# A change to a kernel

A Trainium2 kernel in raw Bass. Each change is traced through the code before it is run; then its result is given, and at the end why.

## The inputs

From the reference program:

~~~python
D_MODEL = 2048
BATCH = 1
SEQ = 256
DEPTH = 1
D_MIX = D_MODEL
SB_HEAD_DIM = 64
SB_WIDTH = D_MIX // 4
SB_HEADS = SB_WIDTH // SB_HEAD_DIM
SSM_WIDTH = D_MIX // 4
SSM_GROUP_CH = 16
SSM_GROUPS = SSM_WIDTH // SSM_GROUP_CH
SSM_STATE = 64
DIFF_WIDTH = D_MIX - SB_WIDTH - SSM_WIDTH
DIFF_HEAD_DIM = 64
DIFF_V_DIM = 2 * DIFF_HEAD_DIM
DIFF_HEADS = DIFF_WIDTH // DIFF_V_DIM
IN_COLS = 3 * SB_WIDTH + SSM_WIDTH + 3 * DIFF_WIDTH
N_GROUPS = 4
EXPERTS_PER_GROUP = 8
N_EXPERTS = N_GROUPS * EXPERTS_PER_GROUP
TOP_K_IN_GROUP = 2
D_EXPERT = D_MODEL // 4
Q_BLOCK = 128
EPS = 1e-6
kernel_name = 'hybrid_sb_s5_diffattn_hmoe'
~~~

The reference program's inputs, by name, type and shape:

~~~text
x: float32 [1, 256, 2048]
norm_mix_g: float32 [1, 2048]
w_in: float32 [1, 2048, 5120]
sb_norm_g: float32 [1, 512]
ssm_lam_re: float32 [1, 32, 64]
ssm_lam_im: float32 [1, 32, 64]
ssm_b_re: float32 [1, 32, 64, 16]
ssm_b_im: float32 [1, 32, 64, 16]
ssm_c_re: float32 [1, 32, 16, 64]
ssm_c_im: float32 [1, 32, 16, 64]
ssm_d: float32 [1, 32, 16]
ssm_log_dt: float32 [1, 32]
ssm_w_glu: float32 [1, 512, 512]
ssm_b_glu: float32 [1, 512]
ssm_norm_g: float32 [1, 512]
diff_lq1: float32 [1, 64]
diff_lk1: float32 [1, 64]
diff_lq2: float32 [1, 64]
diff_lk2: float32 [1, 64]
diff_subln_g: float32 [1, 128]
w_out: float32 [1, 2048, 2048]
norm_ffn_g: float32 [1, 2048]
router_group_w: float32 [1, 2048, 4]
router_group_b: float32 [1, 4]
router_expert_w: float32 [1, 4, 2048, 8]
router_expert_b: float32 [1, 4, 8]
expert_w1: float32 [1, 32, 2048, 512]
expert_w3: float32 [1, 32, 2048, 512]
expert_w2: float32 [1, 32, 512, 2048]
final_norm_g: float32 [2048]
~~~

## The kernel

This version passes the check below. Parts that the changes do not touch are left out, as marked.

~~~python
import concourse.bass as bass
from concourse import mybir
from contextlib import ExitStack
import math
D = 2048
T = 256
P = 128
TB = T // P
DC = D // P
SBW = D // 4
SBH = SBW // 64
SSW = D // 4
# ... lines 13 to 16 left out
NG, EPG = 4, 8
NE = NG * EPG
DE = D // 4
EC = DE // P
# ... lines 21 to 25 left out
SLOTS_A = 2
# ... lines 27 to 35 stand in the diff
NB = len(BLOCKS)
OUT_UNITS = [[(8 * half + c, o) for c in range(8)] for o, half in ((0, 0), (1, 0))]
# ... lines 38 to 40 left out
UNITS_A = 2 * NB + len(OUT_UNITS)
# ... lines 42 to 57 left out
def build(nc, x, norm_mix_g, w_in, sb_norm_g, lam_re, lam_im, b_re, b_im, c_re, c_im, ssm_d, log_dt,
          w_glu, b_glu, ssm_norm_g, lq1, lk1, lq2, lk2, subln_g, w_out, norm_ffn_g,
          rg_w, rg_b, re_w, re_b, e_w1, e_w3, e_w2, final_g, out):
    F = mybir.dt.float32
    BF = mybir.dt.bfloat16
    I32 = mybir.dt.int32
    ALU = mybir.AluOpType
    ACT = mybir.ActivationFunctionType
    AX = mybir.AxisListType.X
    ds = bass.ds
    ctx = ExitStack()
    with ctx:
        def sb(name, shape, dt=F):
            return ctx.enter_context(nc.sbuf_tensor(name, shape, dt))
        def sem(name):
            return ctx.enter_context(nc.semaphore(name))
# ... lines 74 to 77 left out
        reg_t_at = -(-nc.sbuf_base // 32) * 32
        reg_t = sb("reg_t", [P, DC * T])
        reg_y_at = -(-nc.sbuf_base // 32) * 32
        reg_y = sb("reg_y", [P, DC * T])
        R = mybir.dt.float32r
        act_hi = nc.alloc_sbuf_tensor_at("act_hi", [P, DC, T], R, offset=reg_t_at)
        act_x = ring4[:, 2 * UW:3 * UW].rearrange("p (c t) -> p c t", t=T)
# ... lines 85 to 96 stand in the diff
            return (j + 4) % SLOTS_B
        def used(n_, k):
            return n_ * 6 + SLOTS_B + k
        def unit(s):
            return slot(s).rearrange("p (c n) -> p c n", n=512)
        def unit2(s):
            return slot(s).rearrange("p (c n) -> p c n", n=D)
        def v3(ap, b):
            return ap.rearrange("p (a b) -> p a b", b=b)
        xt = v3(reg_x[:, :], D)
# ... lines 107 to 139 left out
        ident = sb("ident", [P, P])
        ones = sb("ones", [P, P])
        tri_neg = sb("tri_neg", [P, P])
        ones_neg = sb("ones_neg", [P, P])
        ident_b = sb("ident_b", [P, P], BF)
# ... lines 145 to 151 left out
        iota_s = sb("iota_s", [P, SLOT])
# ... lines 153 to 164 left out
        lamv = sb("lamv", [P, 4, 64])
        lam_s = sb("lam_s", [P, 8])
        rmsc = sb("rmsc", [P, 16])
        dfc = sb("dfc", [P, 2, 16])
# ... lines 169 to 175 stand in the diff
        df_p1 = [at[r][:, P:3 * P] for r in range(2)]
        def out_bank(o, b):
            return (pj[b], pj[2 + b], at[2 + b], pj[b])[o]
        ring_in = [sem(f"ring_in{i}") for i in range(SLOTS_B)]
# ... lines 180 to 184 left out
        slot_free = sem("slot_free")
# ... lines 186 to 193 left out
        gr_in = sem("gr_in")
        x2_in = sem("x2_in")
        fg_in = sem("fg_in")
# ... lines 197 to 199 left out
        vchain = sem("vchain")
# ... lines 201 to 253 left out
        lam_exp = sem("lam_exp")
# ... lines 255 to 273 stand in the diff
        e_gev = sem("e_gev")
        e_gs = sem("e_gs")
        e_gsev = sem("e_gsev")
        e_st = sem("e_st")
        e_stev = sem("e_stev")
        e_a1 = sem("e_a1")
        e_a3 = sem("e_a3")
        e_hT = sem("e_hT")
        e_silu = sem("e_silu")
        e_h = sem("e_h")
# ... lines 284 to 286 left out
        e_acc = sem("e_acc")
        f_sq = sem("f_sq")
        f_rs = sem("f_rs")
# ... lines 290 to 335 stand in the diff
        x_v = x.rearrange("o (b p) d -> p (o b) d", p=P)
# ... lines 337 to 343 stand in the diff
                sp.dma_start(xt[:, b, :], x_v[:, b, :]).then_inc(x_in[b], 16)
            sp.dma_start(spar[:, 0, :], lam_re.rearrange("l (j h) n -> (l j) (h n)", h=2)).then_inc(lam_in, 16)
            sp.dma_start(spar[:, 1, :], lam_im.rearrange("l (j h) n -> (l j) (h n)", h=2)).then_inc(lam_in, 16)
            sp.dma_start(dt2[:, :], log_dt.rearrange("l (j h) -> (l j) h", h=2)).then_inc(lam_in, 16)
            sp.dma_start(prow[:, 0, :], norm_mix_g.rearrange("l (c p) -> (l c) p", p=P)).then_inc(par_in, 16)
            sp.dma_start(prow[:, 1, :], norm_ffn_g.rearrange("l (c p) -> (l c) p", p=P)).then_inc(par_in, 16)
            for i, r in enumerate((sb_norm_g, ssm_norm_g, b_glu)):
                sp.dma_start(prow[4 * i:4 * i + 4, 2, :], r.rearrange("l (c p) -> (l c) p", p=P)).then_inc(par_in, 16)
# ... lines 352 to 367 left out
            for n in range(UNITS_A):
                s = n % SLOTS_A
                if n < 2 * NB:
                    c0 = BLOCKS[n // 2][2]
                    src = w_in_u[:, 8 * (n % 2):8 * (n % 2) + 8, c0:c0 + 512]
                else:
                    (c0, o), (c1, o1) = OUT_UNITS[n - 2 * NB][0], OUT_UNITS[n - 2 * NB][-1]
                    src = w_out_u[:, c0:c1 + 1, 512 * o:512 * o1 + 512]
# ... lines 376 to 383 left out
                if n == 12:
                    sp.wait_ge(sy_used, ST)
                    for b in range(TB):
                        sp.dma_start(xt[:, b, :], x_v[:, b, :]).then_inc(x2_in, 16)
            def item(n_, e):
                for k in range(6):
                    s = slot_of(k)
                    sp.wait_ge(slot_free, n_ * 6 + k + 1)
# ... lines 392 to 404 stand in the diff
                sp.dma_start(out_v[:, k // 2, w], xt[:, k // 2, w]).then_inc(f_st, 16)
            sp.wait_ge(f_st, 16 * 2 * TB)
        @block.gpsimd
        def _(g):
            n = [0]
            def link(ins):
                n[0] += 1
                ins.then_inc(gchain, 1)
                g.wait_ge(gchain, n[0])
            G = nc.gpsimd
# ... lines 415 to 453 left out
            def x_low(chunks):
                for c in chunks:
                    g.wait_ge(row_used, R0 - DC + c + 1)
                    G.tensor_tensor(act_lo[:, c, :], act_x[:, c, :], act_hi[:, c, :], ALU.subtract).then_inc(x_lo, 1)
            g.wait_ge(x_hi, 1)
            x_low(range(0, 12))
# ... lines 460 to 475 stand in the diff
            cp = ACT.Copy
            half = D // 2
            a.wait_ge(x_in[0], 16)
            A.activation(xn[:, 0, :], xt[:, 0, :], ACT.Square, accum_out=rmsc[:, 0:1]).then_inc(xsum, 1)
            a.wait_ge(x_in[1], 16)
            A.activation(xn[:, 1, 0:half], xt[:, 1, 0:half], ACT.Square, accum_out=rmsc[:, 14:15]).then_inc(xsum, 1)
# ... lines 482 to 505 left out
            def evac(n_):
# ... lines 507 to 509 left out
                for k in range(2):
                    src = pj[2 * (n_ % 2) + k]
# ... lines 512 to 641 left out
            y_high(3)
# ... lines 643 to 651 stand in the diff
                    c = 2 * n_ + k
                    last = A.activation(h_T[:, c, :], pj[2 + n_ % 2][:, k * T:(k + 1) * T], cp, scale=g_ffn[:, c:c + 1])
                last.then_inc(tr_evac, 1)
            highs(rows_out(5))
# ... lines 656 to 723 stand in the diff
        @block.vector
        def _(v):
            V = nc.vector
            n = [0]
            def link(ins):
                n[0] += 1
                ins.then_inc(vchain, 1)
                v.wait_ge(vchain, n[0])
            MAGIC = 1.5 * 2.0 ** 23
            def exp_rows(dst, src, k, f, t, kint):
                link(V.tensor_scalar(dst, src, -87.0, 88.0, ALU.max, ALU.min))
                src = dst
# ... lines 736 to 747 left out
            half = D // 2
            V.scalar_tensor_tensor(xn[:, 1, half:], xt[:, 1, half:], 1.0, xt[:, 1, half:], ALU.mult, ALU.mult,
                                   accum_out=rmsc[:, 15:16]).then_inc(xsum, 1)
# ... lines 751 to 914 left out
            def df_max(h):
# ... lines 916 to 918 left out
                mx = dfc[:, h % 2, 8:12]
# ... lines 920 to 964 left out
                    y_low(2)
# ... lines 966 to 977 stand in the diff
                last = V.tensor_scalar(h_T[:, c, :], pj[3][:, k * T:(k + 1) * T], g_ffn[:, c:c + 1], None, ALU.mult)
            last.then_inc(tr_evac, 1)
            v.wait_ge(h_sq, 4)
# ... lines 981 to 986 stand in the diff
            v.wait_ge(rt_done, 1)
            v.wait_ge(rw_in, 16 * 7)
            for b in range(TB):
                last = V.scalar_tensor_tensor(lg[:, b, :], at[0][:, 36 * b:36 * b + 36], rmsc[:, 10 + b:11 + b], rbias[:, :],
                                              ALU.mult, ALU.add)
# ... lines 992 to 998 stand in the diff
                link(V.reduce_max(r_mx, r_tp[:, :, 0:w], axis=AX))
                link(V.tensor_tensor(dst, r_tp[:, :, 0:w], along(r_mx, w), ALU.is_equal))
            o4 = [P, TB, NG, EPG]
# ... lines 1002 to 1104 stand in the diff
            def v_down(n_, q):
# ... lines 1106 to 1111 left out
            def v_add(i_, ks):
                for k in ks:
                    b, c = k // 4, k % 4
# ... lines 1115 to 1157 stand in the diff
                v.wait_ge(f_sq, 2 * b + 1)
                link(V.reduce_sum(rmsc[:, 12 + b:13 + b], fin[:, 4 * b:4 * b + 4], axis=AX))
                V.tensor_scalar(rmsc[:, 2 + b:3 + b], rmsc[:, 12 + b:13 + b], 1.0 / D, EPS, ALU.mult, ALU.add).then_inc(f_rs, 1)
                v.wait_ge(f_sq, 2 * b + 2)
                V.reciprocal(rmsc[:, 6 + b:7 + b], rmsc[:, 4 + b:5 + b]).then_inc(f_rs, 1)
# ... lines 1163 to 1167 left out
        def _(pe):
            M = nc.tensor.matmul
# ... lines 1170 to 1457 left out
            pe.sem_inc(slot_free, 2)
# ... lines 1459 to 1464 stand in the diff
            M(at[1][:, NE:2 * NE], ones_b[:, :], selb[:, 0, :], start=False, stop=True)
            M(at[2][:, 0:NE], ones_b[:, :], selb[:, 0, :], start=True, stop=False)
            M(at[2][:, 0:NE], ones_b[:, :], selb[:, 1, :], start=False, stop=True).then_inc(rk_done, 1)
# ... lines 1468 to 1500 stand in the diff
                for half in halves:
                    s = landed(n_, 2 * m + half)
# ... lines 1503 to 1509 stand in the diff
                for m, (ready, src) in enumerate(((e_a1, a1), (e_a3, a3))):
                    pe.wait_ge(ready, n_ + 1)
                    for f in range(EC):
                        last = M(psb[2][:, 256 * m + 64 * f:256 * m + 64 * f + 64], src[:, f * P:(f + 1) * P], stack2[:, :],
                                 start=True, stop=True)
                last.then_inc(e_hT, 1)
            def down(n_):
                pe.wait_ge(e_h, n_ + 2)
                for half in range(2):
# ... lines 1519 to 1524 left out
                    last.then_inc(slot_free, 1)
            def combine(i_, ks):
                for k in ks:
                    b, c = k // 4, k % 4
                    w = slice(512 * c, 512 * c + 512)
                    if k >= 2:
# ... lines 1531 to 1586 stand in the diff
        'diff_lq2', 'diff_lk2', 'diff_subln_g', 'w_out', 'norm_ffn_g', 'router_group_w', 'router_group_b',
        'router_expert_w', 'router_expert_b', 'expert_w1', 'expert_w3', 'expert_w2', 'final_norm_g']
_OUTS = [((1, T, D), 'float32')]
# ... lines 1590 to 1607 left out
~~~

## The check

Each version is built for the chip and then run in the instruction-level simulator with its race detector on. The run must end, and the outputs must be finite and agree with the reference within bounds. A version can fail by a data race, a semaphore race, a deadlock, NaN or inf, wrong values, a read of memory that it has not written, or a refusal by the build. The simulator fills memory that was never written with NaN and refuses most reads of bytes that still belong to an earlier tile. The race detector takes semaphore waits and drains, with what follows from them, as order. Queue order serves between TensorE's matmuls and transposes, except in the row-tile case below; on another engine it does not order a compute instruction's write after an earlier compute instruction's read, whatever the distance. It also counts as data races, when nothing orders them, two engines on one PSUM bank and 32-partition quadrant, reads included; two matmuls from different row tiles of one tiling mode into one bank and quadrant; and two Pool instructions in which different Q7 cores both read or both write the same 16 partitions, the cores being counted from each operand's start partition. A wait on an engine's compute instruction covers its earlier compute instructions. Most reads of SBUF or PSUM bytes last written under another tensor's name are refused, padding included.

## Change 1, to the kernel above

~~~diff
--- before.py
+++ after.py
@@ -27,9 +27,13 @@
 SLOTS_B = 6
 SLOT = 64
 QE = P // SLOT
+QG = 4
+HG = QG // QE
 ITERS = NE // QE
+GROUPS = NE // QG
 PASSES = T // SLOT
 EXTRA = 8
+ITEMS = NE + EXTRA
 BLOCKS = ([("u", 0, 3 * SBW)] + [("sbq", 0, 0), ("sbk", 0, SBW), ("sbv", 0, 2 * SBW)]
           + [(k, i, 3 * SBW + SSW + o * (D - SBW - SSW) + 512 * i)
              for i in range(2) for o, k in enumerate(("dfq", "dfk", "dfv"))])
@@ -85,12 +89,17 @@
         act_lo = nc.alloc_sbuf_tensor_at("act_lo", [P, DC, T], R, offset=ring4_at + 4 * 2 * UW)
         w_hi = nc.alloc_sbuf_tensor_at("w_hi", [P, BUFS, 512], R, offset=ring4_at + 4 * 3 * UW)
         w_lo = nc.alloc_sbuf_tensor_at("w_lo", [P, BUFS, 512], R, offset=ring4_at + 4 * (3 * UW + BUFS * 512))
+        reg_s_at = -(-nc.sbuf_base // 32) * 32
         reg_s = sb("reg_s", [P, 4096])
         reg_d_at = -(-nc.sbuf_base // 32) * 32
         reg_d = sb("reg_d", [P, 8192])
         selT = nc.alloc_sbuf_tensor_at("selT", [P, T], R, offset=reg_y_at + 4 * 3584)
-        y_hi_t = nc.alloc_sbuf_tensor_at("y_hi_t", [P, D], R, offset=reg_d_at + 4 * 4096)
-        y_lo_t = nc.alloc_sbuf_tensor_at("y_lo_t", [P, D], R, offset=reg_d_at + 4 * 6144)
+        y_hi_t = nc.alloc_sbuf_tensor_at("y_hi_t", [P, D], R, offset=reg_t_at)
+        y_lo_t = nc.alloc_sbuf_tensor_at("y_lo_t", [P, D], R, offset=reg_t_at + 4 * 2048)
+        h_hi = nc.alloc_sbuf_tensor_at("h_hi", [P, TB, DC, P], R, offset=reg_d_at)
+        h_lo = nc.alloc_sbuf_tensor_at("h_lo", [P, TB, DC, P], R, offset=reg_d_at + 4 * 4096)
+        selS = nc.alloc_sbuf_tensor_at("selS", [P, TB, QG, SLOT], R, offset=reg_s_at + 4 * 3136)
+        ident_r = nc.alloc_sbuf_tensor_at("ident_r", [P, P], R, offset=reg_s_at + 4 * 3712)
         def slot(s):
             return ring4[:, s * UW:(s + 1) * UW] if s < 4 else reg_e[:, (s - 4) * UW:(s - 3) * UW]
         def slot_of(j):
@@ -169,7 +178,8 @@
         rw = sb("rw", [P, DC, 4 + NE])
         rbias = sb("rbias", [P, 4 + NE])
         g_rows = sb("g_rows", [P, DC])
-        g_slot = lamv[:, 3, 0:QE]
+        g_slot = lamv[:, 3, 0:2 * QG].rearrange("p (q k) -> p q k", k=2)
+        rg = lamv[:, 2, 0:4 * QG].rearrange("p (b q k) -> p b q k", b=2, k=2)
         psb = [ctx.enter_context(nc.psum_tensor(f"ps{i}", [P, 512], F)) for i in range(8)]
         pj, at = psb[0:4], psb[4:8]
         df_p0 = [at[r][:, 0:P] for r in range(2)]
@@ -255,19 +265,16 @@
         h_add = sem("h_add")
         h_sq = sem("h_sq")
         h_rs = sem("h_rs")
-        hn_s = sem("hn_s")
-        h_hi = sem("h_hi")
-        h_r1 = sem("h_r1")
-        h_r1_v = sem("h_r1_v")
-        h_mid = sem("h_mid")
-        h_lo = sem("h_lo")
-        h_lo_v = sem("h_lo_v")
         rt_done = sem("rt_done")
         rt_sel = sem("rt_sel")
         rt_m = sem("rt_m")
         rt_e = sem("rt_e")
         rk_done = sem("rk_done")
         rk_ready = sem("rk_ready")
+        hp_hi = sem("hp_hi")
+        hp_lo = sem("hp_lo")
+        id_r = sem("id_r")
+        e_in = sem("e_in")
         e_sel = sem("e_sel")
         e_selw = sem("e_selw")
         e_gath = sem("e_gath")
@@ -290,46 +297,42 @@
         f_out = sem("f_out")
         f_st = sem("f_st")
         block = ctx.enter_context(nc.Block())
-        hi = reg_t[:, 0:2048].bitcast(BF).rearrange("p (b d) -> p b d", d=D)
-        mid = reg_t[:, 2048:4096].bitcast(BF).rearrange("p (b d) -> p b d", d=D)
-        lo = reg_s[:, 0:2048].bitcast(BF).rearrange("p (b d) -> p b d", d=D)
         lg = v3(reg_s[:, 2048:2048 + 2 * 36], 36)
         sel = v3(reg_s[:, 2128:2128 + 2 * NE], NE)
         selb = reg_s[:, 2256:2256 + NE].bitcast(BF).rearrange("p (b e) -> p b e", e=NE)
-        x_cnt = reg_s[:, 2192:2192 + NE]
-        x_q = v3(reg_s[:, 2288:2288 + 2 * NE], NE)
+        x_p = v3(reg_s[:, 2288:2288 + 2 * NE], NE)
         rtmp = reg_s[:, 2352:2352 + 256]
-        posx = v3(reg_s[:, 2608:2608 + 2 * (NE + EXTRA)], NE + EXTRA)
-        gatx = v3(reg_s[:, 2688:2688 + 2 * (NE + EXTRA)], NE + EXTRA)
-        pos, gat = posx[:, :, 0:NE], gatx[:, :, 0:NE]
         x_n = reg_s[:, 2768:2768 + NE]
-        x_c = reg_s[:, 2800:2800 + NE]
-        x_e = reg_s[:, 2832:2832 + NE]
-        x_id = reg_s[:, 2864:2864 + EXTRA]
+        x_cc = reg_s[:, 2800:2800 + NE + 1]
+        x_c, x_e = x_cc[:, 0:NE], x_cc[:, 1:NE + 1]
         n_extra = reg_s[:, 2872:2873].bitcast(I32)
-        ids = reg_s[:, 2880:2880 + EXTRA].bitcast(I32)
-        x_in_e = v3(reg_s[:, 2900:2900 + EXTRA * NE], NE)
-        x_t = reg_s[:, 3156:3156 + 2 * EXTRA * NE].rearrange("p (b x e) -> p b x e", b=2, e=NE)
+        x_sum = v3(reg_s[:, 2874:2876], 1)
+        x_r = v3(reg_s[:, 2876:2880], 2)
+        x_g = v3(reg_s[:, 2880:2884], 2)
+        x_d = reg_s[:, 2888:2904].rearrange("p (b r q) -> p b r q", b=2, r=2)
+        x_m = reg_s[:, 2904:2920].rearrange("p (b r q) -> p b r q", b=2, r=2)
+        x_w = reg_s[:, 2608:2624].rearrange("p (b r q) -> p b r q", b=2, r=2)
+        ids = reg_s[:, 2920:2920 + ITEMS].bitcast(I32)
+        c_int = reg_s[:, 2960:2960 + NE].bitcast(I32)
+        x_id = reg_s[:, 2640:2640 + ITEMS]
+        iota_q = reg_s[:, 3840:3840 + QG * SLOT]
+        x_t = v3(reg_t[:, 2048:2048 + ITEMS * NE], NE)
         r_ = lambda o, w: v3(rtmp[:, o:o + 2 * w], w)
         r_gm, r_m1, r_m2, r_mx, r_gs, r_dn, r_w1, r_w2 = (r_(2 * i, 1) for i in range(8))
         r_tp, r_el, r_e1, r_e2, r_s8, r_g8, r_t8 = (r_(16 + 16 * i, EPG) for i in range(7))
         r_goh, r_xg, r_ex, r_desc = r_(128, NG), r_(136, 5), r_(146, 5), rtmp[:, 156:164]
         r_big = rtmp[:, 164:228].rearrange("p (b k e) -> p b k e", b=2, e=EPG)
-        xeT = v3(reg_y[:, 0:2048], P)
+        r_d1, r_d2, r_lt, r_dw = (r_(228 + 2 * i, 1) for i in range(4))
+        xeT = [v3(t[:, 0:2048], QG * SLOT) for t in (reg_y, reg_s)]
         a1 = reg_y[:, 2048:2560]
         a3 = reg_y[:, 2560:3072]
         hs = reg_y[:, 3072:3328]
         hT = v3(reg_y[:, 3328:3584], SLOT)
-        selS = reg_y[:, 3840:3968].bitcast(BF).rearrange("p (b q s) -> p b q s", b=2, q=QE)
-        selW = reg_s[:, 3840:4096].rearrange("p (b q s) -> p b q s", b=2, q=QE)
-        hn = v3(reg_d[:, 0:4096], D)
-        hr1 = v3(reg_d[:, 4096:8192], D)
-        def piece(t, u):
-            return t[:, u % 2, D // 2 * (u // 2):D // 2 * (u // 2) + D // 2].rearrange("p (c q) -> p c q", q=P)
-        def x_piece(u):
-            return xt[:, u % 2, :].rearrange("p (q c) -> p c q", c=DC)[:, 8 * (u // 2):8 * (u // 2) + 8, :]
-        fg = reg_d[:, 0:2048]
-        junk = (reg_d[:, 2048:4096], reg_y[:, 0:2048])
+        h_sq_t = reg_s[:, 0:2048].rearrange("p (k b n) -> p k b n", k=2, b=TB)
+        def h_columns(b, k):
+            return xt[:, b, 512 * k:512 * k + 512].rearrange("p (q c) -> p c q", c=DC)
+        fg = slot(slot_of(0))[:, 0:D]
+        junk = reg_y[:, 0:2048]
         fin = dfc[:, 0, 0:8]
         w_in_u = w_in.rearrange("l (c p) n -> p (l c) n", p=P)
         w_out_u = w_out.rearrange("l (c p) n -> p (l c) n", p=P)
@@ -337,7 +340,7 @@
         out_v = out.rearrange("o (b p) d -> p (o b) d", p=P)
         w1_v = e_w1.rearrange("l e (p h c) n -> p (l e) h c n", h=2, p=P)
         w3_v = e_w3.rearrange("l e (p h c) n -> p (l e) h c n", h=2, p=P)
-        w2_v = e_w2.rearrange("l e (h c p) n -> p (l e) h c n", h=2, p=P)
+        w2_v = e_w2.rearrange("l e (p h c) n -> p (l e) h c n", h=2, p=P)
         @block.sync
         def _(sp):
             for b in range(TB):
@@ -392,13 +395,12 @@
                     w = (w1_v, w3_v, w2_v)[k // 2]
                     src = w[:, ds(e, 1), k % 2, :, :]
                     sp.dma_start(unit(s) if k < 4 else unit2(s), src.rearrange("p e c n -> p (e c) n")).then_inc(ring_in[s], 16)
-            with sp.Fori(0, NE) as e:
-                item(e, e)
-            sp.wait_ge(rk_ready, 2)
-            extra = sp.value_load(n_extra[0:1, 0:1], min_val=0, max_val=EXTRA - 1)
-            with sp.If(extra > 0):
-                with sp.Fori(0, extra) as x_:
-                    item(x_ + NE, sp.value_load(ids[0:1, ds(x_, 1)], min_val=0, max_val=NE - 1))
+            item(0, 0)
+            sp.wait_ge(rk_ready, 1)
+            with sp.Fori(1, NE) as e:
+                item(sp.value_load(c_int[0:1, ds(e, 1)], min_val=1, max_val=ITEMS - 1), e)
+            sp.wait_ge(slot_free, (sp.value_load(n_extra[0:1, 0:1], min_val=0, max_val=EXTRA - 1) + NE) * 6 + 1)
+            sp.dma_start(fg, final_g.unsqueeze(0).broadcast_to([P, D])).then_inc(fg_in, 16)
             for k in range(2 * TB):
                 sp.wait_ge(f_out, k + 1)
                 w = slice(D // 2 * (k % 2), D // 2 * (k % 2) + D // 2)
@@ -460,16 +462,16 @@
             lows(R0)
             x_low(range(12, DC))
             lows(ROWS)
-            def h_rest(u):
-                g.wait_ge(h_hi, u + 1)
-                G.tensor_tensor(piece(hr1, u), piece(hn, u), piece(hi, u), ALU.subtract).then_inc(h_r1, 1)
-            def h_low(u):
-                g.wait_ge(h_mid, u + 1)
-                G.tensor_tensor(piece(lo, u), piece(hr1, u), piece(mid, u), ALU.subtract).then_inc(h_lo, 1)
-            for u in range(2):
-                h_rest(u)
-            h_low(1)
-            h_low(3)
+            def item_landed(e):
+                for k in range(6):
+                    s = slot_of(k)
+                    base = 16 * (UNITS_A // SLOTS_A) if s < SLOTS_A else 0
+                    g.wait_ge(ring_in[s], e * 16 + base + 16)
+                    g.sem_inc(e_in, 1)
+            item_landed(0)
+            g.wait_ge(rk_ready, 2)
+            with g.Fori(1, ITEMS) as i_:
+                item_landed(g.value_load(ids[0:1, ds(i_, 1)], min_val=0, max_val=NE - 1))
         @block.scalar
         def _(a):
             A = nc.scalar
@@ -643,9 +645,14 @@
             def h_squares(k):
                 a.wait_ge(h_add, TB * (k + 1))
                 w = slice(512 * k, 512 * k + 512)
+                if k >= 2:
+                    a.wait_ge(h_sq, k - 1)
                 for b in range(TB):
-                    last = A.activation(hr1[:, b, w], xt[:, b, w], ACT.Square, accum_out=fin[:, 4 * b + k:4 * b + k + 1])
+                    last = A.activation(h_sq_t[:, k % 2, b, :], xt[:, b, w], ACT.Square, accum_out=fin[:, 4 * b + k:4 * b + k + 1])
                 last.then_inc(h_sq, 1)
+            def h_high(k):
+                for b in range(TB):
+                    A.activation(h_hi[:, b, :, 32 * k:32 * k + 32], h_columns(b, k), cp).then_inc(hp_hi, 1)
             def h_evac(n_):
                 a.wait_ge(tr_done, DC // 2 + n_ + 1)
                 for k in range(2):
@@ -656,68 +663,64 @@
             h_squares(0)
             h_squares(1)
             highs(rows_out(6))
-            h_squares(2)
             h_evac(0)
             h_evac(1)
+            h_high(0)
             highs(rows_out(6) + 4)
+            h_squares(2)
             h_evac(2)
             h_evac(3)
+            h_high(1)
             highs(rows_out(7))
             h_evac(4)
             h_evac(5)
+            h_high(2)
             highs(rows_out(8))
             h_squares(3)
             h_evac(6)
+            h_high(3)
+            A.activation(ident_r[:, :], ident[:, :], cp).then_inc(id_r, 1)
             a.wait_ge(h_rs, 1)
             A.activation(rmsc[:, 4:6], rmsc[:, 2:4], ACT.Sqrt).then_inc(achain, 1)
-            a.wait_ge(h_rs, 2)
-            def h_high(u):
-                if u < 2:
-                    A.activation(piece(hn, u), x_piece(u), cp, scale=rmsc[:, 10 + u % 2:11 + u % 2]).then_inc(hn_s, 1)
-                A.activation(piece(hi, u), x_piece(u), cp, scale=rmsc[:, 10 + u % 2:11 + u % 2]).then_inc(h_hi, 1)
-            def h_middle(u):
-                a.wait_ge(h_r1 if u < 2 else h_r1_v, u % 2 + 1)
-                A.activation(piece(mid, u), piece(hr1, u), cp).then_inc(h_mid, 1)
-            for u in range(4):
-                h_high(u)
-            for u in range(4):
-                h_middle(u)
             a.wait_ge(rt_m, 1)
             A.activation(r_ex, r_xg, ACT.Exp).then_inc(rt_e, 1)
-            a.wait_ge(h_r1, 2)
-            a.dma_start(fg, final_g.unsqueeze(0).broadcast_to([P, D])).then_inc(fg_in, 16)
             def a_silu(n_):
                 a.wait_ge(e_hT, n_ + 1)
                 a.wait_ge(e_h, n_ + 1)
                 A.activation(hs, psb[2][:, 0:256], ACT.Silu).then_inc(e_silu, 1)
-            def a_up(n_):
+            def a_up(g_, n_, q):
                 a.wait_ge(slot_free, used(n_, 2))
                 a.wait_ge(e_hT, n_ + 1)
-                A.activation(a1, psb[0][:, :], cp).then_inc(e_a1, 1)
+                a.wait_ge(e_gsev, g_ + 1)
+                A.activation(v3(a1, P), psb[0][:, :].rearrange("p (q f) -> p f q", f=EC), cp,
+                             scale=g_slot[:, q, 0:1]).then_inc(e_a1, 1)
             def a_down(i_, n_, q):
                 a.wait_ge(slot_free, used(n_, 6))
                 a.wait_ge(e_comb, i_ * 8 + 1)
                 for k in range(4):
                     A.activation(y_hi_t[64 * q:64 * q + 64, 512 * k:512 * k + 512],
                                  psb[3 + k // 2][64 * (k % 2):64 * (k % 2) + 64, :], cp).then_inc(e_yhi, 1)
-            def a_items(i_, n0, nq):
+            def a_items(i_, g_, n0, h, nq):
                 for q in range(nq):
-                    a_up(n0 + q)
+                    a_up(g_, n0 + q, QE * h + q)
                     a.wait_ge(e_hT, n0 + q + 2)
                     a_silu(n0 + q)
                     a_down(i_, n0 + q, q)
-            with a.Fori(0, ITERS) as it:
-                a_items(it, it * QE, QE)
-            a.wait_ge(rk_ready, 2)
+            with a.Fori(0, GROUPS) as it:
+                for h in range(HG):
+                    a_items(it * HG + h, it, it * QG + QE * h, h, QE)
+            a.wait_ge(rk_ready, 1)
             extra = a.value_load(n_extra[0:1, 0:1], min_val=0, max_val=EXTRA - 1)
             with a.If(extra > 0):
                 with a.Fori(0, extra) as x_:
-                    a_items(x_ + ITERS, x_ + NE, 1)
+                    a_items(x_ + ITERS, x_ + GROUPS, x_ + NE, 0, 1)
             for b in range(TB):
+                if b:
+                    a.wait_ge(f_sq, 1)
                 for c in range(4):
                     a.wait_ge(e_acc, (extra + (ITERS - 1)) * 8 + 4 * b + c + 2)
                     w = slice(512 * c, 512 * c + 512)
-                    last = A.activation(junk[b][:, w], xt[:, b, w], ACT.Square, accum_out=fin[:, 4 * b + c:4 * b + c + 1])
+                    last = A.activation(junk[:, w], xt[:, b, w], ACT.Square, accum_out=fin[:, 4 * b + c:4 * b + c + 1])
                 last.then_inc(f_sq, 1)
                 a.wait_ge(f_rs, 2 * b + 1)
                 A.activation(rmsc[:, 4 + b:5 + b], rmsc[:, 2 + b:3 + b], ACT.Sqrt).then_inc(f_sq, 1)
@@ -966,12 +969,22 @@
             v.wait_ge(nrt, 4)
             df_norm(4, 4).then_inc(ny, 1)
             y_low(3)
+            V.memset(x_cc[:, 0:1], 0.0)
+            for k in range(QG):
+                V.tensor_scalar(iota_q[:, SLOT * k:SLOT * k + SLOT], iota_s[:, :], float(SLOT * k + 1), None, ALU.add)
+            def h_low(k):
+                v.wait_ge(hp_hi, TB * (k + 1))
+                for b in range(TB):
+                    V.tensor_tensor(h_lo[:, b, :, 32 * k:32 * k + 32], h_columns(b, k), h_hi[:, b, :, 32 * k:32 * k + 32],
+                                    ALU.subtract).then_inc(hp_lo, 1)
             v.wait_ge(x2_in, 16 * TB)
             for k in range(4):
                 v.wait_ge(row_used, rows_out((5, 5, 6, 8)[k]))
                 for b in range(TB):
                     w = slice(512 * k, 512 * k + 512)
                     V.tensor_tensor(xt[:, b, w], out_bank(k, b)[:, :], xt[:, b, w], ALU.add).then_inc(h_add, 1)
+                if k:
+                    h_low(k - 1)
             v.wait_ge(tr_done, DC)
             for k in range(2):
                 c = DC - 2 + k
@@ -981,6 +994,7 @@
             link(V.reduce_sum(rmsc[:, 8:10], v3(fin, 4), axis=AX))
             V.tensor_scalar(rmsc[:, 2:4], rmsc[:, 8:10], 1.0 / D, EPS, ALU.mult, ALU.add).then_inc(h_rs, 1)
             link(V.tensor_scalar(r_desc, iota_s[:, 0:EPG], -1.0, float(EPG), ALU.mult, ALU.add))
+            h_low(3)
             v.wait_ge(achain, 2)
             V.reciprocal(rmsc[:, 10:12], rmsc[:, 4:6]).then_inc(h_rs, 1)
             v.wait_ge(h_rs, 2)
@@ -992,7 +1006,7 @@
             link(last)
             def along(ap, w):
                 return ap.broadcast_to([P, TB, w])
-            def first_hit(dst, src, mx, w):
+            def first_hit(dst, src, mx, r_mx, w):
                 link(V.reduce_max(mx, src, axis=AX))
                 link(V.tensor_tensor(r_tp[:, :, 0:w], src, along(mx, w), ALU.is_ge))
                 link(V.tensor_tensor(r_tp[:, :, 0:w], r_tp[:, :, 0:w], r_desc[:, 0:w].unsqueeze(1).broadcast_to([P, TB, w]), ALU.mult))
@@ -1002,103 +1016,93 @@
             g4 = r_goh.unsqueeze(3).broadcast_to(o4)
             def by_group(ap):
                 return ap.unsqueeze(2).broadcast_to(o4)
-            first_hit(r_goh, lg[:, :, 0:NG], r_gm, NG)
+            first_hit(r_goh, lg[:, :, 0:NG], r_gm, r_mx, NG)
             V.tensor_tensor(r_xg[:, :, 0:NG], lg[:, :, 0:NG], along(r_gm, NG), ALU.subtract)
             link(V.tensor_tensor(r_big, lg[:, :, NG:].rearrange("p b (k e) -> p b k e", e=EPG), g4, ALU.mult))
             link(V.reduce_sum(r_el, r_big.rearrange("p b k e -> p b e k"), axis=AX))
-            first_hit(r_e1, r_el, r_m1, EPG)
+            first_hit(r_e1, r_el, r_m1, r_d1, EPG)
             link(V.scalar_tensor_tensor(r_el, r_e1, NEG, r_el, ALU.mult, ALU.add))
-            first_hit(r_e2, r_el, r_m2, EPG)
+            first_hit(r_e2, r_el, r_m2, r_d2, EPG)
             V.tensor_tensor(r_xg[:, :, NG:NG + 1], r_m2, r_m1, ALU.subtract).then_inc(rt_m, 1)
             link(V.tensor_tensor(r_s8, r_e1, r_e2, ALU.add))
-            sel4, gat4, selb4 = (t.rearrange("p b (k e) -> p b k e", e=EPG) for t in (sel, gat, selb))
+            sel4, selb4 = (t.rearrange("p b (k e) -> p b k e", e=EPG) for t in (sel, selb))
             V.tensor_tensor(selb4, by_group(r_s8), g4, ALU.mult).then_inc(rt_sel, 1)
             link(V.tensor_tensor(sel4, by_group(r_s8), g4, ALU.mult))
             v.wait_ge(rk_done, 1)
             rk = at[1][:, 0:2 * NE].rearrange("p (b e) -> p b e", e=NE)
-            V.tensor_copy(x_cnt, at[2][:, 0:NE])
-            link(V.scalar_tensor_tensor(pos, rk, 1.0, sel[:, :, :], ALU.add, ALU.mult))
-            V.tensor_scalar(pos, pos, 1.0, None, ALU.subtract).then_inc(rk_ready, 1)
-            v.wait_ge(rk_ready, 1)
-            def extra_items():
-                link(V.tensor_scalar(x_n, x_cnt, float(SLOT), None, ALU.is_gt))
-                for k in range(2, PASSES):
-                    link(V.scalar_tensor_tensor(x_n, x_cnt, float(SLOT * k), x_n, ALU.is_gt, ALU.add))
-                link(V.tensor_tensor_scan(x_e, ones[:, 0:NE], x_n, 0.0, ALU.mult, ALU.add))
-                link(V.tensor_tensor(x_c, x_e, x_n, ALU.subtract))
-                V.tensor_copy(n_extra, x_e[:, NE - 1:NE])
-                o8, o9 = [P, EXTRA, NE], [P, TB, EXTRA, NE]
-                c8, e8 = x_c.unsqueeze(1).broadcast_to(o8), x_e.unsqueeze(1).broadcast_to(o8)
-                i8 = iota_s[:, 0:EXTRA].unsqueeze(2).broadcast_to(o8)
-                V.tensor_tensor(x_in_e, i8, c8, ALU.is_ge)
-                link(V.tensor_tensor(x_t[:, 1], i8, e8, ALU.is_lt))
-                link(V.tensor_tensor(x_in_e, x_in_e, x_t[:, 1], ALU.mult))
-                link(V.tensor_tensor(x_t[:, 0], x_in_e, iota_s[:, 0:NE].unsqueeze(1).broadcast_to(o8), ALU.mult))
-                link(V.reduce_sum(x_id, x_t[:, 0], axis=AX))
-                V.tensor_copy(ids, x_id)
-                link(V.tensor_scalar(x_c, x_c, 1.0, float(SLOT), ALU.subtract, ALU.mult))
-                link(V.tensor_tensor(x_q[:, :, :], pos, x_c.unsqueeze(1).broadcast_to([P, TB, NE]), ALU.add))
-                x9 = x_in_e.unsqueeze(1).broadcast_to(o9)
-                link(V.tensor_tensor(x_t, x9, x_q.unsqueeze(2).broadcast_to(o9), ALU.mult))
-                link(V.reduce_sum(posx[:, :, NE:], x_t, axis=AX))
-                V.scalar_tensor_tensor(posx[:, :, NE:], iota_s[:, 0:EXTRA].unsqueeze(1).broadcast_to([P, TB, EXTRA]), -float(SLOT),
-                                       posx[:, :, NE:], ALU.mult, ALU.add)
-                link(V.tensor_tensor(x_t, x9, gat.unsqueeze(2).broadcast_to(o9), ALU.mult))
-                V.reduce_sum(gatx[:, :, NE:], x_t, axis=AX).then_inc(rk_ready, 1)
-                v.wait_ge(rk_ready, 2)
-            v.sem_inc(e_h, 1)
-            v.sem_inc(e_acc, 1)
-            v.wait_ge(gr_in, 16)
-            gfb = g_rows[:, :].unsqueeze(2).broadcast_to([P, DC, P])
-            def select_slots(i_, n0, nq):
-                ob3 = [P, nq, SLOT]
+            cnt = at[2][:, 0:NE]
+            link(V.tensor_scalar(x_n, cnt, float(SLOT), 1.0, ALU.is_gt, ALU.add))
+            for k in range(2, PASSES):
+                link(V.scalar_tensor_tensor(x_n, cnt, float(SLOT * k), x_n, ALU.is_gt, ALU.add))
+            link(V.tensor_tensor_scan(x_e, ones[:, 0:NE], x_n, 0.0, ALU.mult, ALU.add))
+            link(V.scalar_tensor_tensor(x_p, x_c.unsqueeze(1).broadcast_to([P, TB, NE]), float(SLOT), rk, ALU.mult, ALU.add))
+            link(V.scalar_tensor_tensor(x_p, x_p, 1.0, sel, ALU.add, ALU.mult))
+            V.reduce_max(x_r[:, :, 0:1], x_p, axis=AX)
+            link(V.reduce_sum(x_sum, x_p, axis=AX))
+            link(V.tensor_tensor(x_r[:, :, 1:2], x_sum, x_r[:, :, 0:1], ALU.subtract))
+            def select_slots(nq):
+                w = nq * SLOT
+                out = [selS[:, b, 0:nq, :].rearrange("p q s -> p (q s)") for b in range(TB)]
                 for b in range(TB):
-                    at_s = posx[:, b, ds(n0, nq)].unsqueeze(2).broadcast_to(ob3)
-                    last = V.tensor_tensor(selS[:, b, 0:nq, :], at_s, iota_s[:, :].unsqueeze(1).broadcast_to(ob3), ALU.is_equal)
+                    last = V.tensor_scalar(out[b], iota_q[:, 0:w], x_r[:, b, 0:1], None, ALU.is_equal)
+                link(last)
+                for b in range(TB):
+                    last = V.scalar_tensor_tensor(out[b], iota_q[:, 0:w], x_r[:, b, 1:2], out[b], ALU.is_equal, ALU.add)
                 last.then_inc(e_sel, 1)
-            def select_weights(i_, n0, nq):
-                ob3 = [P, nq, SLOT]
-                v.wait_ge(e_sel, i_ + 1)
-                for b in range(TB):
-                    w = gatx[:, b, ds(n0, nq)].unsqueeze(2).broadcast_to(ob3)
-                    last = V.tensor_tensor(selW[:, b, 0:nq, :], selS[:, b, 0:nq, :], w, ALU.mult)
-                last.then_inc(e_selw, 1)
-            select_slots(0, 0, QE)
-            def h_low(u):
-                v.wait_ge(h_mid, u + 1)
-                V.tensor_tensor(piece(lo, u), piece(hr1, u), piece(mid, u), ALU.subtract).then_inc(h_lo_v, 1)
-            def h_rest(u):
-                v.wait_ge(h_hi, u + 1)
-                V.scalar_tensor_tensor(piece(hr1, u), x_piece(u), rmsc[:, 10 + u % 2:11 + u % 2], piece(hi, u),
-                                       ALU.mult, ALU.subtract).then_inc(h_r1_v, 1)
-            h_rest(2)
-            h_low(0)
-            h_rest(3)
-            h_low(2)
+            def select_weights(nq):
+                o4 = [P, TB, 2, nq]
+                d, m, w = (t[:, :, :, 0:nq] for t in (x_d, x_m, x_w))
+                base = iota_q[:, 0:nq * SLOT:SLOT].unsqueeze(1).unsqueeze(1).broadcast_to(o4)
+                link(V.tensor_tensor(d, x_r.unsqueeze(3).broadcast_to(o4), base, ALU.subtract))
+                link(V.tensor_scalar(m, d, 0.0, None, ALU.is_ge))
+                link(V.scalar_tensor_tensor(m, d, float(SLOT), m, ALU.is_lt, ALU.mult))
+                link(V.tensor_tensor(w, m, x_g.unsqueeze(3).broadcast_to(o4), ALU.mult))
+                V.tensor_tensor(rg[:, :, 0:nq, 1], w[:, :, 0, :], w[:, :, 1, :], ALU.add).then_inc(e_selw, 1)
+            def first_items():
+                V.tensor_copy(c_int, x_c)
+                V.tensor_scalar(n_extra, x_e[:, NE - 1:NE], float(NE), None, ALU.subtract).then_inc(rk_ready, 1)
+            def item_experts():
+                o8 = [P, ITEMS, NE]
+                link(V.tensor_tensor(x_t, iota_s[:, 0:ITEMS].unsqueeze(2).broadcast_to(o8), x_e.unsqueeze(1).broadcast_to(o8),
+                                     ALU.is_ge))
+                link(V.reduce_sum(x_id, x_t, axis=AX))
+                V.tensor_scalar(ids, x_id, float(NE - 1), None, ALU.min).then_inc(rk_ready, 1)
             def gates():
                 v.wait_ge(rt_e, 1)
                 ex2 = r_ex[:, :, NG:NG + 1]
                 link(V.reduce_sum(r_gs, r_ex[:, :, 0:NG], axis=AX))
                 link(V.scalar_tensor_tensor(r_dn, ex2, 1.0, r_gs, ALU.add, ALU.mult))
                 link(V.reciprocal(r_w1, r_dn))
+                V.tensor_tensor(r_lt, r_d1, r_d2, ALU.is_lt)
                 link(V.tensor_tensor(r_w2, r_w1, ex2, ALU.mult))
-                V.tensor_tensor(r_g8, r_e1, along(r_w1, EPG), ALU.mult)
-                link(V.tensor_tensor(r_t8, r_e2, along(r_w2, EPG), ALU.mult))
-                link(V.tensor_tensor(r_g8, r_g8, r_t8, ALU.add))
-                link(V.tensor_tensor(gat4, by_group(r_g8), g4, ALU.mult))
-            def v_gather(i_, ns):
-                for k in range(4):
-                    v.wait_ge(e_gath, i_ * 4 + k + 1)
-                    V.tensor_tensor(xeT[:, 4 * k:4 * k + 4, 0:ns], v3(psb[(0, 1, 5, 0)[k]][:, :], P)[:, :, 0:ns],
-                                    gfb[:, 4 * k:4 * k + 4, 0:ns], ALU.mult).then_inc(e_gev, 1)
-            def v_gates(i_):
-                v.wait_ge(e_gs, i_ + 1)
-                V.tensor_copy(g_slot, psb[7][:, 0:QE]).then_inc(e_gsev, 1)
-                v.wait_ge(e_gsev, i_ + 1)
+                link(V.tensor_tensor(r_dw, r_w1, r_w2, ALU.subtract))
+                link(V.tensor_tensor(r_dw, r_dw, r_lt, ALU.mult))
+                V.tensor_tensor(x_g[:, :, 0:1], r_w2, r_dw, ALU.add)
+                link(V.tensor_tensor(x_g[:, :, 1:2], r_w1, r_dw, ALU.subtract))
+                rms2 = rmsc[:, 10:12].unsqueeze(2)
+                V.tensor_copy(rg[:, :, :, 0], rms2.broadcast_to([P, TB, QG]))
+                link(V.tensor_tensor(x_g, x_g, rms2.broadcast_to([P, TB, 2]), ALU.mult))
+            select_slots(QG)
+            first_items()
+            v.sem_inc(e_h, 1)
+            v.sem_inc(e_acc, 1)
+            v.wait_ge(gr_in, 16)
+            def v_gather(g_, nq):
+                w = nq * SLOT
+                for m in range(DC // 2):
+                    v.wait_ge(e_gath, g_ * 8 + m + 1)
+                    V.tensor_tensor(xeT[m // 4][:, 2 * (m % 4):2 * (m % 4) + 2, 0:w],
+                                    v3(psb[(0, 1, 5)[m % 3]][:, :], QG * SLOT)[:, :, 0:w],
+                                    g_rows[:, 2 * m:2 * m + 2].unsqueeze(2).broadcast_to([P, 2, w]), ALU.mult).then_inc(e_gev, 1)
+            def v_gates(g_):
+                v.wait_ge(e_gs, g_ + 1)
+                V.tensor_copy(lamv[:, 3, 0:2 * QG], psb[7][:, 0:2 * QG]).then_inc(e_gsev, 1)
+                v.wait_ge(e_gsev, g_ + 1)
             def v_up(n_, q):
                 v.wait_ge(slot_free, used(n_, 4))
                 v.wait_ge(e_hT, n_ + 1)
-                V.tensor_scalar(a3, psb[1][:, :], g_slot[:, q:q + 1], None, ALU.mult).then_inc(e_a3, 1)
+                V.tensor_scalar(v3(a3, P), psb[1][:, :].rearrange("p (q f) -> p f q", f=EC), g_slot[:, q, 1:2], None,
+                                ALU.mult).then_inc(e_a3, 1)
             def v_hidden(n_):
                 v.wait_ge(e_silu, n_ + 1)
                 V.tensor_tensor(hT[:, :, :], v3(psb[2][:, 256:512], SLOT), v3(hs, SLOT), ALU.mult).then_inc(e_h, 1)
@@ -1115,43 +1119,52 @@
                     v.wait_ge(e_comb, i_ * 8 + k + 2)
                     w = slice(512 * c, 512 * c + 512)
                     V.tensor_tensor(xt[:, b, w], psb[6 + k % 2][:, :], xt[:, b, w], ALU.add).then_inc(e_acc, 1)
-            def v_select(i_, n1, nq):
+            def v_turned(i_):
                 v.wait_ge(e_st, i_ + 1)
                 V.tensor_copy(selT[:, :], psb[5][:, 0:T]).then_inc(e_stev, 1)
-                select_slots(i_ + 1, n1, nq)
-                select_weights(i_ + 1, n1, nq)
-            def v_items(i_, n0, nq, first=False):
+            def next_group(nq):
+                link(V.tensor_scalar(x_r, x_r, float(nq * SLOT), None, ALU.subtract))
+                select_slots(nq)
+                select_weights(nq)
+            def v_items(i_, g_, n0, h, nq, first=False):
                 if first:
-                    v_gather(0, P)
+                    v_gather(0, QG)
                     gates()
-                    select_weights(0, 0, QE)
-                    extra_items()
+                    select_weights(QG)
                     v_gates(0)
                 else:
                     v_add(i_ - 1, (0, 1, 2, 3))
-                v_up(n0, 0)
+                v_up(n0, QE * h)
                 if not first:
                     v_add(i_ - 1, (4, 5))
                 v_hidden(n0)
-                if not first:
+                if first:
+                    item_experts()
+                else:
                     v_add(i_ - 1, (6, 7))
-                v_select(i_, n0 + nq, nq)
+                v_turned(i_)
+                if h == HG - 1 or nq == 1:
+                    next_group(QG if nq == QE else 1)
                 v_down(n0, 0)
                 if nq == 2:
-                    v_up(n0 + 1, 1)
+                    v_up(n0 + 1, QE * h + 1)
                     v_hidden(n0 + 1)
-                v_gather(i_ + 1, nq * SLOT)
-                v_gates(i_ + 1)
+                if h == HG - 1 or nq == 1:
+                    v_gather(g_ + 1, QG if nq == QE else 1)
+                    v_gates(g_ + 1)
                 if nq == 2:
                     v_down(n0 + 1, 1)
-            v_items(0, 0, QE, first=True)
-            with v.Fori(1, ITERS) as it:
-                v_items(it, it * QE, QE)
-            V.memset(selS[:, :, 1, :], 0.0)
+            v_items(0, 0, 0, 0, QE, first=True)
+            for h in range(1, HG):
+                v_items(h, 0, QE * h, h, QE)
+            with v.Fori(1, GROUPS) as it:
+                for h in range(HG):
+                    v_items(it * HG + h, it, it * QG + QE * h, h, QE)
+            V.memset(selS[:, :, 1, :].bitcast(F), 0.0)
             extra = v.value_load(n_extra[0:1, 0:1], min_val=0, max_val=EXTRA - 1)
             with v.If(extra > 0):
                 with v.Fori(0, extra) as x_:
-                    v_items(x_ + ITERS, x_ + NE, 1)
+                    v_items(x_ + ITERS, x_ + GROUPS, x_ + NE, 0, 1)
             v_add(extra + (ITERS - 1), range(8))
             v.wait_ge(fg_in, 16)
             for b in range(TB):
@@ -1459,6 +1472,10 @@
             h_logits(2)
             h_transpose(3)
             h_logits(3)
+            def keep_clock(n_):
+                for _i in range(n_):
+                    M(psb[7][:, :], ident[:, :], xt[:, 0, 0:512], start=True, stop=True)
+            keep_clock(6)
             pe.wait_ge(rt_sel, 1)
             M(at[1][:, 0:NE], before_b[:, :], selb[:, 0, :], start=True, stop=True)
             M(at[1][:, NE:2 * NE], before_b[:, :], selb[:, 1, :], start=True, stop=False)
@@ -1468,33 +1485,29 @@
             pe.sem_inc(e_hT, 1)
             pe.sem_inc(e_comb, 1)
             def landed(n_, k):
-                s = slot_of(k)
-                base = 16 * (UNITS_A // SLOTS_A) if s < SLOTS_A else 0
-                pe.wait_ge(ring_in[s], n_ * 16 + base + 16)
-                return s
-            def gather(i_, ns, first=False):
-                pe.wait_ge(e_sel, i_ + 1)
+                pe.wait_ge(e_in, n_ * 6 + k + 1)
+                return slot_of(k)
+            def gather(g_, nq):
+                w = nq * SLOT
+                pe.wait_ge(e_sel, g_ + 1)
                 for c in range(DC):
-                    bank = (0, 1, 5, 0)[c // 4]
-                    if first and c % 8 == 0:
-                        pe.wait_ge(h_lo, c // 8 + 1)
-                        pe.wait_ge(h_lo_v, c // 8 + 1)
-                    if c == 12:
-                        pe.wait_ge(e_gev, i_ * 4 + 1)
+                    bank, o = psb[(0, 1, 5)[c // 2 % 3]], c % 2 * QG * SLOT
+                    if c >= 6 and c % 2 == 0:
+                        pe.wait_ge(e_gev, g_ * 8 + c // 2 - 2)
                     k = 0
-                    for part in (hi, mid, lo):
+                    for part in (h_hi, h_lo):
                         for b in range(TB):
-                            last = M(psb[bank][:, (c % 4) * P:(c % 4) * P + ns], part[:, b, c * P:(c + 1) * P],
-                                     selS[:, b, 0:ns // SLOT, :].rearrange("p q s -> p (q s)"), start=k == 0, stop=k == 5)
+                            last = M(bank[:, o:o + w], part[:, b, c, :], selS[:, b, 0:nq, :].rearrange("p q s -> p (q s)"),
+                                     start=k == 0, stop=k == 3)
                             k += 1
-                    if c % 4 == 3:
+                    if c % 2 == 1:
                         last.then_inc(e_gath, 1)
-            def gates(i_, nq):
-                pe.wait_ge(e_selw, i_ + 1)
+            def gates(g_, nq):
+                pe.wait_ge(e_selw, g_ + 1)
                 for q in range(nq):
                     for b in range(TB):
                         for k in range(2):
-                            last = M(psb[7][64 * k:64 * k + 64, q:q + 1], selW[:, b, q, :], ones[:, 0:1],
+                            last = M(psb[7][64 * k:64 * k + 64, 2 * q:2 * q + 2], selS[:, b, q, :].bitcast(F), rg[:, b, q, :],
                                      start=b == 0 and q == 0, stop=b == 1, skip_group_check=True)
                 last.then_inc(e_gs, 1)
             def up(n_, q, m, halves):
@@ -1503,7 +1516,7 @@
                     for c in range(8):
                         cc = 8 * half + c
                         i = c % 2
-                        last = M(psb[m][64 * i:64 * i + 64, :], xeT[:, cc, 64 * q:64 * q + 64], unit(s)[:, c, :],
+                        last = M(psb[m][64 * i:64 * i + 64, :], xeT[half][:, c, 64 * q:64 * q + 64], unit(s)[:, c, :],
                                  start=cc < 2, stop=cc >= DC - 2)
                     last.then_inc(slot_free, 1)
             def turn(n_):
@@ -1531,56 +1544,64 @@
                         pe.wait_ge(e_acc, i_ * 8 + k)
                     M(psb[6 + k % 2][:, :], selT[:, b * P:b * P + P], y_hi_t[:, w], start=True, stop=False)
                     M(psb[6 + k % 2][:, :], selT[:, b * P:b * P + P], y_lo_t[:, w], start=False, stop=True).then_inc(e_comb, 1)
-            def slots_to_rows(i_):
-                pe.wait_ge(e_gev, i_ * 4 + 4)
+            def slots_to_rows(i_, h):
                 for b in range(TB):
-                    last = M(psb[5][:, b * P:b * P + P], selS[:, b, :, :].rearrange("p q s -> p (q s)"), ident_b[:, :],
-                             start=True, stop=True)
+                    last = M(psb[5][:, b * P:b * P + P], selS[:, b, QE * h:QE * h + QE, :].rearrange("p q s -> p (q s)"),
+                             ident_r[:, :], start=True, stop=True)
                 last.then_inc(e_st, 1)
-            def pe_items(i_, n0, nq, first=False):
-                pe.wait_ge(e_gev, i_ * 4 + 4)
-                up(n0, 0, 0, (0, 1))
+            def pe_items(i_, g_, n0, h, nq, first=False):
+                if h == 0:
+                    pe.wait_ge(e_gev, g_ * 8 + 8)
+                up(n0, QE * h, 0, (0, 1))
                 if first:
-                    gates(0, QE)
+                    gates(0, QG)
                 else:
                     pe.wait_ge(e_stev, i_)
                     pe.wait_ge(e_ylo, n0)
-                    pe.wait_ge(e_gsev, i_ + 1)
+                    if h == 0:
+                        pe.wait_ge(e_gsev, g_ + 1)
                     combine(i_ - 1, (0, 1))
-                up(n0, 0, 1, (0,))
+                up(n0, QE * h, 1, (0,))
                 if not first:
                     combine(i_ - 1, (2, 3))
-                up(n0, 0, 1, (1,))
+                up(n0, QE * h, 1, (1,))
                 if not first:
                     combine(i_ - 1, (4, 5))
                 turn(n0)
                 if not first:
                     combine(i_ - 1, (6, 7))
-                slots_to_rows(i_)
+                slots_to_rows(i_, h)
                 down(n0)
                 if nq == 2:
-                    up(n0 + 1, 1, 0, (0, 1))
-                    up(n0 + 1, 1, 1, (0, 1))
+                    up(n0 + 1, QE * h + 1, 0, (0, 1))
+                    up(n0 + 1, QE * h + 1, 1, (0, 1))
                     turn(n0 + 1)
-                pe.wait_ge(e_stev, i_ + 1)
-                gather(i_ + 1, nq * SLOT)
-                pe.wait_ge(e_acc, i_ * 8 + 1)
-                gates(i_ + 1, nq)
+                if h == HG - 1 or nq == 1:
+                    pe.wait_ge(e_stev, i_ + 1)
+                    gather(g_ + 1, QG if nq == QE else 1)
+                    pe.wait_ge(e_acc, i_ * 8 + 1)
+                    gates(g_ + 1, QG if nq == QE else 1)
                 if nq == 2:
                     pe.wait_ge(e_ylo, n0 + 1)
                     down(n0 + 1)
-            gather(0, P, first=True)
-            pe_items(0, 0, QE, first=True)
-            with pe.Fori(1, ITERS) as it:
-                pe_items(it, it * QE, QE)
-            pe.wait_ge(rk_ready, 2)
+            keep_clock(3)
+            pe.wait_ge(hp_lo, 4 * TB)
+            pe.wait_ge(id_r, 1)
+            gather(0, QG)
+            pe_items(0, 0, 0, 0, QE, first=True)
+            for h in range(1, HG):
+                pe_items(h, 0, QE * h, h, QE)
+            with pe.Fori(1, GROUPS) as it:
+                for h in range(HG):
+                    pe_items(it * HG + h, it, it * QG + QE * h, h, QE)
+            pe.wait_ge(rk_ready, 1)
             extra = pe.value_load(n_extra[0:1, 0:1], min_val=0, max_val=EXTRA - 1)
             with pe.If(extra > 0):
                 with pe.Fori(0, extra) as x_:
-                    pe_items(x_ + ITERS, x_ + NE, 1)
+                    pe_items(x_ + ITERS, x_ + GROUPS, x_ + NE, 0, 1)
             pe.wait_ge(e_stev, extra + ITERS)
             pe.wait_ge(e_ylo, extra + NE)
-            pe.wait_ge(e_gsev, extra + (ITERS + 1))
+            pe.wait_ge(e_gsev, extra + (GROUPS + 1))
             combine(extra + (ITERS - 1), range(8))
 _INS = ['x', 'norm_mix_g', 'w_in', 'sb_norm_g', 'ssm_lam_re', 'ssm_lam_im', 'ssm_b_re', 'ssm_b_im', 'ssm_c_re',
         'ssm_c_im', 'ssm_d', 'ssm_log_dt', 'ssm_w_glu', 'ssm_b_glu', 'ssm_norm_g', 'diff_lq1', 'diff_lk1',
~~~

### Trace

1. The hunks, in order.
 - Constants QG=4, HG=2, GROUPS=8, ITEMS=40.
 - Tensors: y_hi_t and y_lo_t move to reg_t; h_hi and h_lo go over reg_d; selS and ident_r go into reg_s.
 - g_slot and rg lie in lamv.
 - Semaphores: the h_* split ones go; hp_hi, hp_lo, id_r, e_in arrive.
 - Views: xeT in reg_y and reg_s, x_t in reg_t, fg in a ring slot. The w2 layout changes.
 - SP loads each expert once and then fg. Pool turns ring_in into e_in.
 - ACT: h_high, scaled a1, one junk. DVE: h_low, new ranking, selection and weights, grouped items.
 - PE: keep_clock, two-part gather, 2-column gates, grouped items.

2. Space inside reg_s. xeT[1] and h_sq_t take 0:2048, lg 2048:2120, sel 2128:2192, selb 2256:2288, x_p 2288:2352, rtmp 2352:2608, x_w 2608:2624, x_id 2640:2680, x_n 2768:2800, x_cc 2800:2833, n_extra 2872, x_sum 2874, x_r 2876, x_g 2880:2884, x_d 2888:2904, x_m 2904:2920, ids 2920:2960, c_int 2960:2992, selS 3136:3648, ident_r 3712:3840, iota_q 3840:4096. No two overlap while both live. The last new rtmp field ends at 236 of 256.

3. reg_t. x_t covers 2048:3328 and y_lo_t starts at 2048. Can they collide? `item_experts()` stands before `v_down(n0, 0)` on DVE, and its links finish both the write and the read of x_t first. The y_hi_t write covers 0:2048 only. The bytes are read as y_lo_t only after v_down on both halves. Closed.

4. Early writes. `V.memset(x_cc[:, 0:1], 0.0)` and iota_q come after y_low(3) but before the x2_in wait. Does another engine still use those columns? The attention's use of reg_s is left out, so nothing printed shows a conflict. h_squares writes 0:2048 only after h_add, which follows an output projection.

5. h split order: is there a cycle? DVE h_low(0) waits for hp_hi 2. ACT reaches h_high(0) after h_evac(1), which needs the k=0 transposes. Their banks pj[2..3] are freed by h_add k=1, which DVE does before h_low(0). ACT's h_squares(2) needs h_add 6, which DVE reaches after h_low(0). h_high(1) needs evac 3, then DVE k=3, then squares(3), then h_high(3). DVE issues h_rs 1 before h_low(3). No cycle appears, though PE's transpose order is left out.
 h_sq_t alternates halves; squares(2) waits for h_sq 1 and squares(3) for h_sq 2. Closed.

6. Layout. h_columns(b,k) gives feature 512k+16q+c, stored at column 32k+q of chunk c. w1 is "(p h c)", so row p*16+8h+c meets partition p=32k+q. This agrees. For w2, row 4p+2h+c; a1 reads PSUM "p (q f) -> p f q", so chunk f holds feature 4q+f on partition q after turn. This agrees.

7. Ranking. x_n = 1+extras, x_e is the inclusive sum and x_c the exclusive one. x_p = (64*x_c + rank + 1)*sel. The maximum is the higher expert's slot, sum minus maximum the other's. iota_q is 1-based, so equality matches. With 512 assignments the extras are at most 7, so x_e is at most 39, inside ITEMS. The id of item i counts the x_e ≤ i, clamped at 31.
 Gates: r_d = 8 - index. d1<d2 means top-1 is the higher expert, and then x_g[0]=w1. Right in both cases.

8. Weights. d = x_r - {1,65,129,193}, tested for 0≤d<64. rg[...,1] is gate*rms and rg[...,0] is rms. The matmuls give g_slot on both 64-row halves. a1 is scaled by rms and a3 by gate*rms, which matches the unnormalised h. In psb[7] only q=0, b=0 starts; its clear covers the bank in those quadrants, and later columns overwrite and then accumulate, as the Trainium skill's PSUM page states for groups on disjoint columns.

9. Loading. SP waits for slot_free ≥ c_int[e]*6+k+1 and loads expert e. Pool waits for ring_in[s] ≥ 16e+base+16 and adds one to e_in; PE waits for 6n+k+1. Can expert e+1 overwrite early when expert e has two items? c_int[e+1] counts both, so the release of the second is required. Could Pool's wait be met by a later DMA? That DMA needs PE's release, which needs this e_in. For the tail, ids=31 and the waits are already met. c_int is written before the instruction that raises rk_ready to 1, and ids by the one that raises it to 2. fg waits for (32+extra)*6+1, the first release of the last item. Closed.

10. Group trips. Group 0: i=0 (h=0), i=1 (h=1). Gather m uses banks 0,1,5,0,1,5,0,1; at m=3 PE waits for e_gev 8g+1, at m=7 for 8g+5, whose banks match. Bank 5 before the gather: e_stev i+1. Banks 0 and 1: turn(n0+1) waited for e_a1 and e_a3. At h=1 the e_gsev wait is gone. Is bank 7 free for combine(0,(0,1))? e_stev 1 comes after v_gates(0) on DVE, and a wait covers earlier instructions. For i=3, e_stev 3 follows v_add(1,(6,7)). Closed.
 selS is rewritten after v_turned (e_st), after v_gather (e_gath) and v_gates (e_gs) of that group. xeT for g+1 is rewritten after PE's ups, through e_gath. g_slot is rewritten after v_hidden(n0+1), which follows ACT's scaled read.

11. Last trip, g=7: next_group(4) subtracts 256, so items 32..35 are selected. The memset zeroes selS q=1, after e_gs 9, before the first extra's e_a3; turn comes before slots_to_rows on PE, so the read is ordered. It is written through a view of selS, so the name holds. With an extra, `next_group(1)` subtracts 64. Final e_gsev: 1+8+extra = extra+GROUPS+1. e_stev ends at ITERS+extra.

12. keep_clock writes psb[7] = at[3], read last by h_add k=2, behind the transposes PE has done. It reads xt, which v_add changes only after e_comb. The single junk: b=1 waits for f_sq 1, and reg_y's last PE reads lie before the e_acc waited for. Operands: each DVE instruction has at most one PSUM input; Pool touches no PSUM. The matmuls pair R with R, or F with F through bitcast.

13. Nothing printed breaks. The riskiest new access is the zeroing and reuse of selS, closed by e_gs before it and e_a3 after it; next is e_in replacing ring_in, closed by c_int counting repeated items. What remains is the early write to reg_s and reg_d reuse beside left-out code, and a builder view on the bitcast memset. The forecast is a pass.

Verdict before the run: it passes the check (chance of passing: 77 in 100).

### Result

The version failed with a data race.

~~~text
RaceCondition: Single-core race (core 0)
READ(reg_s) without proper synchronization with prior op WRITE(reg_s) which is DVE instruction #716, but this READ is only synchronized with DVE instructions through #711.
Prior Instruction I-2725 : DVE TensorScalarPtr out=[dt.float32@reg_s_set+2876:[[4096, 128], [1, 4]]] in=[dt.float32@reg_s_set+2876:[[4096, 128], [1, 4]], 256] op0=AluOpType.subtract reverse0=False op1=AluOpType.bypass reverse1=False apply_transpose=False is_tensor_scalar_addr=False is_scalar_tensor_tensor=False is_tensor_tensor_scan=False negate_second_output=False  update:S[vchain]++1
Current Instruction I-2727 : DVE TensorScalarPtr wait:S[vchain]>=210 out=[dt.float32r@selS_58_set:[[512, 128], [1, 256]]] in=[dt.float32@reg_s_set+3840:[[4096, 128], [1, 256]], dt.float32@reg_s_set+2876:[[4096, 128], [1, 1]]] op0=AluOpType.is_equal reverse0=False op1=AluOpType.bypass reverse1=False apply_transpose=False is_tensor_scalar_addr=False is_scalar_tensor_tensor=False is_tensor_tensor_scan=False negate_second_output=False 
~~~

## Trying a fix

The message: I-2725, DVE instruction #716, subtracts from `x_r` (reg_s columns 2876:2880) and raises `vchain`; I-2727, the first comparison of `select_slots`, reads `x_r` behind `vchain` >= 210, yet is ordered only through #711. `link` waits for the Python count `n[0]`, fixed when the code is built. `next_group` makes 1 + 1 + 4 = 6 links inside `v.Fori(1, GROUPS)`. On its first trip they wait for 210 to 215; on the second `vchain` already stands at 215, so 210 orders nothing. The change set this off: the former per-trip selection used no `link`. The extras' loop and the final `link(V.reduce_sum(...))`, whose build-time count also lags, share the slip. A repair can use waits counted by the group index. A separate semaphore also leaves `vchain` exact after the loops.

~~~diff
--- before.py
+++ after.py
@@ -276,4 +276,5 @@
         id_r = sem("id_r")
         e_in = sem("e_in")
+        e_link = sem("e_link")
         e_sel = sem("e_sel")
         e_selw = sem("e_selw")
@@ -1041,5 +1042,5 @@
             link(V.reduce_sum(x_sum, x_p, axis=AX))
             link(V.tensor_tensor(x_r[:, :, 1:2], x_sum, x_r[:, :, 0:1], ALU.subtract))
-            def select_slots(nq):
+            def select_slots(nq, link=link):
                 w = nq * SLOT
                 out = [selS[:, b, 0:nq, :].rearrange("p q s -> p (q s)") for b in range(TB)]
@@ -1050,5 +1051,5 @@
                     last = V.scalar_tensor_tensor(out[b], iota_q[:, 0:w], x_r[:, b, 1:2], out[b], ALU.is_equal, ALU.add)
                 last.then_inc(e_sel, 1)
-            def select_weights(nq):
+            def select_weights(nq, link=link):
                 o4 = [P, TB, 2, nq]
                 d, m, w = (t[:, :, :, 0:nq] for t in (x_d, x_m, x_w))
@@ -1123,8 +1124,13 @@
                 v.wait_ge(e_st, i_ + 1)
                 V.tensor_copy(selT[:, :], psb[5][:, 0:T]).then_inc(e_stev, 1)
-            def next_group(nq):
-                link(V.tensor_scalar(x_r, x_r, float(nq * SLOT), None, ALU.subtract))
-                select_slots(nq)
-                select_weights(nq)
+            def next_group(g_, nq):
+                m = [0]
+                def chain(ins):
+                    m[0] += 1
+                    ins.then_inc(e_link, 1)
+                    v.wait_ge(e_link, g_ * 6 + m[0])
+                chain(V.tensor_scalar(x_r, x_r, float(nq * SLOT), None, ALU.subtract))
+                select_slots(nq, chain)
+                select_weights(nq, chain)
             def v_items(i_, g_, n0, h, nq, first=False):
                 if first:
@@ -1145,5 +1151,5 @@
                 v_turned(i_)
                 if h == HG - 1 or nq == 1:
-                    next_group(QG if nq == QE else 1)
+                    next_group(g_, QG if nq == QE else 1)
                 v_down(n0, 0)
                 if nq == 2:
~~~

Each call makes six increments of `e_link`, and `g_` runs 0, 1 to 7, then 8 upward, so `g_ * 6 + m[0]` is the exact count on every trip. `vchain` is no longer raised in a loop, which also mends the final reduction. The patch adds one semaphore and several register expressions on DVE. The risks are a register limit in the build and a fault hidden in later trips, the extras or the tail, where the first run did not reach. Chance of passing: 82 in 100.

The patched version passed the check.

The pass confirms that `x_r` needed a wait that counts on every trip or an explicit drain. `e_link` supplies six counted steps per group, so the patch cures the fault, with no more order than the `link` calls were meant to give, and gives up no part of the change. The result does not show whether the extras' loop ran, and the patched version was not run on a chip. With the patch, no printed loop body calls `link`. The body of `v_down`, which these loops call, is left out, so the try's statement that `vchain` is no longer raised in a loop rests on those lines too.

## Why change 1 failed

The race detector takes semaphore waits as order; on VectorE, queue order alone does not make a read after a write safe. The Trainium skill's VectorE page gives the hardware side: the DRAIN does not protect such a read, and a `[P,1]` statistic used as the next operation's scalar was measured stale. A chip could therefore select wrong slots (not run). Before the change, `select_weights` waited for `e_sel` at `i_ + 1`, a run-time count.

The trace in hindsight. Step 11 is where the fault was passed over. It follows the last trip through "next_group(4) subtracts 256, so items 32..35 are selected" and takes the subtract as finished before the comparison. Step 10 likewise checked `selS` against its readers on PE, not the DVE's own chain from `x_r` to `selS` and `x_d`.

No step evaluated `link` on a second trip. The printed code was enough: the helper waits for a Python number, while the neighbouring loop waits use run-time values, such as `v.wait_ge(e_gsev, g_ + 1)`. Seven trips raise `vchain` by 42, yet the counter grew by 6 for that body.

In the starting kernel the `link` calls of `extra_items` ran once, outside any loop. Step 13's "Nothing printed breaks" was false.

To carry over. When a change moves dependent instructions into a run-time loop, compute each wait's threshold on the second trip. In a run-time loop, a helper that waits for a build-time count on a semaphore that is not reset between trips orders only the first trip, and it also weakens the helper's own later waits on that semaphore.
